# A change to a kernel

A Trainium2 kernel in raw Bass. Each change is traced through the code before it is run; then its result is given, and at the end why.

## The inputs

From the reference program:

~~~python
D_MODEL = 2048
BATCH = 1
SEQ = 256
DEPTH = 2
D_MIX = D_MODEL
RET_HEADS = 4
RET_DIM = D_MIX // 4
RET_HEAD_DIM = RET_DIM // RET_HEADS
RET_CHUNK = 128
ROPE_BASE = 10000.0
HG_HEADS = 4
HG_DIM = D_MIX // 4
HG_HEAD_DIM = HG_DIM // HG_HEADS
HG_CHUNK = 64
M_DIM = D_MIX - RET_DIM - HG_DIM
M_HEAD_DIM = 64
M_HEADS = M_DIM // M_HEAD_DIM
M_GROUPS = 2
M_STATE = 128
M_CONV = 4
M_CHUNK = 128
M_CONV_DIM = M_DIM + 2 * M_GROUPS * M_STATE
D_FF = 4 * D_MODEL
DEEPNORM_ALPHA = (2 * DEPTH) ** 0.25
DEEPNORM_BETA = (8 * DEPTH) ** -0.25
LN_EPS = 1e-5
RMS_EPS = 1e-6
N_ADA = 6
IN_SPLITS = (RET_DIM, RET_DIM, RET_DIM, RET_DIM,
             HG_DIM, HG_DIM, HG_DIM, HG_DIM,
             M_DIM, M_CONV_DIM, M_HEADS)
IN_COLS = 4 * RET_DIM + 4 * HG_DIM + M_DIM + M_CONV_DIM + M_HEADS
kernel_name = "hymba_style_ret_hgrn2_ssd_deepnorm_adaln"
_drawn_inputs = setup_inputs
def setup_inputs(seed: int = 0) -> dict:
    key = jax.random.key(seed)
    ks = jax.random.split(key, 20)
    f32 = jnp.float32
    nrm = lambda k, shp, s: jax.random.normal(k, shp, f32) * s
    dt0 = jnp.exp(jax.random.uniform(ks[12], (DEPTH, M_HEADS), f32, math.log(1e-3), math.log(1e-1)))
    return {
        "x": nrm(ks[0], (BATCH, SEQ, D_MODEL), 1.0),
        "c": nrm(ks[1], (BATCH, D_MODEL), 1.0),
        "positions": jnp.tile(jnp.arange(SEQ, dtype=jnp.int32)[None], (BATCH, 1)),
        "lb_logits": nrm(ks[2], (DEPTH, HG_DIM), 0.1),
        "w_in": nrm(ks[3], (DEPTH, D_MODEL, IN_COLS), D_MODEL ** -0.5),
        "w_out": nrm(ks[4], (DEPTH, D_MIX, D_MODEL), D_MIX ** -0.5 * DEEPNORM_BETA),
        "w_ada": nrm(ks[5], (DEPTH, D_MODEL, N_ADA * D_MODEL), 0.3 * D_MODEL ** -0.5),
        "b_ada": nrm(ks[6], (DEPTH, N_ADA * D_MODEL), 0.02),
        "ln_g": 1.0 + nrm(ks[7], (DEPTH, 2, D_MODEL), 0.02),
        "ln_b": nrm(ks[8], (DEPTH, 2, D_MODEL), 0.02),
        "hg_norm_w": 1.0 + nrm(ks[9], (DEPTH, HG_DIM), 0.02),
        "m_conv_w": nrm(ks[10], (DEPTH, M_CONV, M_CONV_DIM), M_CONV ** -0.5),
        "m_conv_b": nrm(ks[11], (DEPTH, M_CONV_DIM), 0.02),
        "m_dt_bias": dt0 + jnp.log(-jnp.expm1(-dt0)),
        "m_a_log": jnp.log(jax.random.uniform(ks[13], (DEPTH, M_HEADS), f32, 1.0, 16.0)),
        "m_d": 1.0 + nrm(ks[14], (DEPTH, M_HEADS), 0.02),
        "m_norm_w": 1.0 + nrm(ks[15], (DEPTH, M_DIM), 0.02),
        "w1": nrm(ks[16], (DEPTH, D_MODEL, D_FF), D_MODEL ** -0.5),
        "w2": nrm(ks[17], (DEPTH, D_FF, D_MODEL), D_FF ** -0.5 * DEEPNORM_BETA),
    }
def setup_inputs(seed=0):
    import zlib
    import numpy as np
    out = dict(_drawn_inputs(seed))
    spreads = {}
    factors = {'lb_logits': 5.962, 'hg_norm_w': 8.0, 'm_conv_b': 5.687, 'm_d': 8.0, 'm_norm_w': 7.327}
    for name, (base, spread) in spreads.items():
        noise = np.random.default_rng([zlib.crc32(name.encode()), seed]).standard_normal(out[name].shape)
        drawn = base * np.exp(spread * noise) if base else spread * noise
        out[name] = __import__('jax').numpy.asarray(drawn.astype(out[name].dtype))
    for name, factor in factors.items():
        out[name] = (out[name] * factor).astype(out[name].dtype)
    return out
~~~

## The kernel

This version passes the check below. Parts that the changes do not touch are left out, as marked.

~~~python
import math
from contextlib import ExitStack
import numpy as np
import concourse.bass as bass
from concourse import mybir
ALU = mybir.AluOpType
ACT = mybir.ActivationFunctionType
AX = mybir.AxisListType
F32 = mybir.dt.float32
F32R = mybir.dt.float32r
BF16 = mybir.dt.bfloat16
I32 = mybir.dt.int32
ds = bass.ds
P = 128
D = 2048
SEQ = 256
DEPTH = 2
KT = D // P
DFF = 4 * D
IN_COLS = 6672
UW = 1024
# ... lines 22 to 28 stand in the diff
POOL_END = FF0 * KT - 8
BY_POOL = [[n for n in range(7, POOL_END) if n % 4 == 3 or (n % 4 == 1 and n // KT in (2, 3, 4, 7))],
           [n for n in range(2 * KT, 5 * KT) if n % 4 == 3 or (n % 4 == 1 and n // KT in (3, 4))]]
# ... lines 32 to 47 stand in the diff
C1 = 6.28125
C2 = 0.001934814453125
C3 = TWO_PI - C1 - C2
MAGIC = 1.5 * 2.0 ** 23
K_ID, K_ML, K_TRI, K_DG = 0, 128, 128 + 9 * 128, 128 + 9 * 128 + 384
K_KEEP = K_DG + 1024
# ... lines 54 to 60 stand in the diff
    k = np.zeros((P, K_ALL), np.float32)
    k[:, K_ID:K_ID + P] = np.eye(P)
# ... lines 63 to 81 left out
def hybrid_trunk(nc, x, c, positions, lb_logits, w_in, w_out, w_ada, b_ada, ln_g, ln_b, hg_norm_w,
                 m_conv_w, m_conv_b, m_dt_bias, m_a_log, m_d, m_norm_w, w1, w2, consts, out):
    with ExitStack() as ctx:
        place = {"at": (nc.sbuf_base + 63) // 64 * 64}
        def sb(name, shape, dt=F32, at=None):
            size = int(np.prod(shape[1:])) * (2 if dt == BF16 else 4)
            if at is None:
                at = place["at"]
                place["at"] += (size + 31) // 32 * 32
            t = nc.alloc_sbuf_tensor_at(name, shape, dt, offset=at)
            return t
# ... lines 93 to 105 left out
        ACC = sb("ACC", [P, UW])
        K = sb("K", [P, K_KEEP])
# ... lines 108 to 111 left out
        ADA = sb("ADA", [P, DEPTH * 96])
# ... lines 113 to 115 left out
        MD = sb("MD", [P, DEPTH * 16])
        DTB = sb("DTB", [16, DEPTH])
# ... lines 118 to 127 stand in the diff
        cCB = sb("cCB", [P, 12])
        cCW = sb("cCW", [P, 4, 12])
# ... lines 130 to 149 left out
        def W(name, kb, shape, dt=F32):
            return sb(name, shape, dt, at=w_at + kb * KB)
# ... lines 152 to 155 left out
        V = W("V", 20, [P, 2, 512])
        SG = W("SG", 24, [P, 2, 512])
# ... lines 158 to 179 left out
        RSG = W("RSG", 12, [P, 2, 512])
# ... lines 181 to 183 left out
        RO = W("RO", 28, [P, 2, 512])
        ZS = W("ZS", 20, [P, 2, 1024])
        JUNK = W("JUNK", 16, [P, 8, P])
        TX = W("TX", 0, [P, 4, SEQ])
# ... lines 188 to 195 stand in the diff
        PACC = [[ACC, W("ACC2", 24, [P, UW])], [W("ACC3", 28, [P, UW]), W("ACC4", 4, [P, UW])]]
        RAW2 = sb("RAW2", [P, PRO_SLOTS - RAW_SLOTS, UW], at=t2h_at)
        ST = W("ST", 0, [P, 3, P])
        LMs = W("LMs", 8, [P, 1024])
        FREQ = W("FREQ", 12, [P, 64])
# ... lines 201 to 210 left out
        class Signal:
            def __init__(self, name, per=0, first=0):
                self.sem = ctx.enter_context(nc.semaphore(name))
                self.per, self.first = per, first
            def at(self, layer, count):
                return self.first + layer * self.per + count
# ... lines 217 to 221 left out
        unit_done = Signal("unit_done", NUNIT, W_SLOTS)
        set_free = Signal("set_free", 7)
        ada_in = [Signal(f"ada_in{i}", 16 * 96) for i in range(2)]
        ada_mac = Signal("ada_mac", 192, 64 + 2)
        ada_sum = Signal("ada_sum", 12, 4)
        ada_cols = Signal("ada_cols", 12, 4)
# ... lines 228 to 233 left out
        t2_T = Signal("t2_T", 3)
        t2_hi = Signal("t2_hi", 16)
        t2_ready = Signal("t2_ready", 16)
# ... lines 237 to 245 left out
        hg_e = Signal("hg_e", 8)
# ... lines 247 to 278 left out
        m_sq = Signal("m_sq", 1)
# ... lines 280 to 284 left out
        r_sm = Signal("r_sm", 4)
# ... lines 286 to 294 stand in the diff
        ln_norm = Signal("ln_norm", 6)
        ln_mul = Signal("ln_mul", 6)
        ff_relu = Signal("ff_relu", 32)
        ff_sq = Signal("ff_sq", 32)
# ... lines 299 to 329 left out
        x_r = x.rearrange("b (r p) n -> p (b r) n", p=P)
# ... lines 331 to 336 stand in the diff
        HG_EARLY = (1, 5)
        M_CUM, M_ARG = [3, 4, 5, 6, 7, 8, 10, 11], [4, 5, 6, 7, 8, 9, 11, 12]
        M_MUL, M_Y = [5, 6, 7, 8, 9, 10, 12, 13], [6, 7, 8, 9, 11, 12, 13, 14]
        def ada_bank(p):
            return 1 if p < 4 else 3
        def width(p):
            return 528 if p == 3 else UW
        def bank(p, b):
# ... lines 345 to 350 stand in the diff
            return a + 1 + 2
# ... lines 352 to 370 left out
        def bc(ap, shape):
            return ap.broadcast_to(shape)
        block = ctx.enter_context(nc.Block())
        @block.sync
        def _(sp):
            def ada_load(a):
# ... lines 377 to 383 stand in the diff
                if layer == 0 and n < RAW_SLOTS:
                    sp.wait_ge(ada_mac.sem, 2 + 64 - PRO_SLOTS + n + 1)
                else:
                    sp.wait_ge(unit_done.sem, unit_done.at(layer, n + 1) - RAW_SLOTS)
                w = src.shape[1]
                sp.dma_start(RAW[:, slot, 0:w], src).then_inc(raw_in[slot].sem, 16)
            for a in range(64):
                if a >= PRO_SLOTS:
                    sp.wait_ge(ada_mac.sem, a - PRO_SLOTS + 3)
                dst, arrived = pro_slot(a)
# ... lines 394 to 423 left out
        def _(pool):
# ... lines 425 to 439 left out
            def add_y(layer, k, half):
                for b in range(4):
                    r, col = b // 2, half * UW + (b % 2) * 512
                    pool.wait_ge(gated.sem, gated.at(layer, k + b + 1))
                    xc = X[:, r, col:col + 512]
                    pool.tensor_tensor(xc, xc, Y4[:, b, :], ALU.add).then_inc(x_add.sem, 1)
            def last_add(layer, k):
                for c in range(2):
                    pool.wait_ge(gated.sem, gated.at(layer, k + c + 1))
                    xc = X[:, 1, UW + c * 512:UW + (c + 1) * 512]
                    pool.tensor_tensor(xc, xc, Y4[:, 2 + c, :], ALU.add).then_inc(x_last.sem, 1)
            def load_ln(layer, s):
                pool.dma_start(LNG[:, :], ln_g_r[ds(layer * 2 + s, 1), :].squeeze(0).partition_broadcast(P)
# ... lines 453 to 458 stand in the diff
                        pool.wait_ge(x_ready.sem, x_ready.at(layer, 4 * s + 1))
                    pool.wait_ge(ln_mul.sem, ln_mul.at(layer, 3 * s + ch))
                    xc = X[:, :, ch * 512:(ch + 1) * 512]
                    pool.tensor_tensor(xc, xc, bc(LNB[:, ch * 512:(ch + 1) * 512].unsqueeze(1), [P, 2, 512]),
                                       ALU.add).then_inc(x_ready.sem, 1)
            for layer in range(DEPTH):
                link.start(layer)
                for p in range(FF0):
                    for kt in range(KT):
# ... lines 468 to 470 left out
                        if p in (2, 3) and kt in HG_X1:
# ... lines 472 to 477 left out
                            pool.tensor_tensor(E2[:, i % 2, 0:7, :], E2[:, i % 2, 0:7, :],
                                               bc(kk.unsqueeze(1), [P, 7, P]), ALU.mult).then_inc(hg_ek.sem, 1)
# ... lines 480 to 505 left out
                        if at in ((5, 4), (5, 8)):
                            r = kt // 4 - 1
                            if r == 0:
                                pool.wait_ge(set_free.sem, set_free.at(layer, 5))
# ... lines 510 to 517 left out
                            pool.tensor_tensor(qh[:, :, 0, :], ah[:, :, 0, :], bh[:, :, 1, :], ALU.subtract)
                            ins = pool.tensor_tensor(qh[:, :, 1, :], bh[:, :, 0, :], ah[:, :, 1, :], ALU.add)
                            if r == 0:
                                link(ins)
                            else:
# ... lines 523 to 535 stand in the diff
                        if by_pool(layer, n + AHEAD):
# ... lines 537 to 539 left out
                            pool.tensor_tensor(WL[:, k, 0:w], RAW[:, k, 0:w],
# ... lines 541 to 546 stand in the diff
                for ch in range(4):
# ... lines 548 to 557 left out
        def _(act):
# ... lines 559 to 611 left out
            def t2_chunk(layer, which, p, banks, kt0, count0, weights=None):
                act.wait_ge(t2_T.sem, t2_T.at(layer, which))
                for i, b in enumerate(banks):
                    kt, k = kt0 + 2 * i, count0 + 2 * i
                    if k >= 6:
                        act.wait_ge(t2_ready.sem, t2_ready.at(layer, k - 2))
# ... lines 618 to 622 left out
            def layer_norm_rows(layer, s, then=None):
                rsqrt(layer, 4 + s, 2)
                act.wait_ge(rs_out.sem, rs_out.at(layer, 4 + s))
                for ch in range(1, 4):
                    for r in range(2):
                        xc = X[:, r, ch * 512:(ch + 1) * 512]
                        ins = act.activation(xc, xc, ACT.Identity, bias=NMR[:, r:r + 1], scale=RR[:, r:r + 1])
# ... lines 630 to 640 stand in the diff
                if p == 0:
                    act.activation(QT[:, 0:2, :], bank(0, 0)[:, :], ACT.Copy)
                    act.activation(QT[:, 2:4, :], bank(0, 1)[:, :], ACT.Copy)
                    act.activation(EQ[:, 0:4, :], bank(0, 2)[:, :], ACT.Sigmoid)
                    ins = act.activation(EQ[:, 4:8, :], bank(0, 3)[:, :], ACT.Sigmoid)
                elif p in (1, 5):
                    val, gate = (V, SG) if p == 1 else (RVv, RSG)
# ... lines 648 to 658 left out
                elif p == 4:
                    act.wait_ge(t2_ready.sem, t2_ready.at(layer, 4))
# ... lines 661 to 682 left out
            for layer in range(DEPTH):
                link.start(layer)
                h_chunk(layer, 0, 0)
                for p in range(FF0):
                    for kt in range(KT):
# ... lines 688 to 766 left out
                        if at == (6, 4):
# ... lines 768 to 771 left out
                            act.activation(RKT[:, 2:4, :], work(6, 3)[:, :], ACT.Copy).then_inc(r_Te.sem, 1)
# ... lines 773 to 783 left out
                        if at == (7, 3):
# ... lines 785 to 788 left out
                            ins.then_inc(m_sq.sem, 1)
# ... lines 790 to 798 stand in the diff
                for g in range(GROUPS):
                    def relu_square(s, b):
                        k, kt = g * 8 + 4 * s + b, 8 * s + 2 * b
                        if b == 0:
                            act.wait_ge(unit_done.sem, unit_done.at(layer, KT * (FF0 + g * 4 + s + 1)))
                            act.wait_ge(x_add.sem, x_add.at(layer, 8 + g * 8))
                        if s or b >= 2:
                            act.wait_ge(ff_sq.sem, ff_sq.at(layer, k - 1))
                        act.activation(R[:, b % 2, :], bank(FF0 + s, b)[:, :], ACT.Relu).then_inc(ff_relu.sem, 1)
                        act.wait_ge(ff_relu.sem, ff_relu.at(layer, k + 1))
                        act.activation(T2h[:, kt:kt + 2, :], R[:, b % 2, :], ACT.Square).then_inc(ff_hi.sem, 1)
                    for m in range(4 * KT):
# ... lines 811 to 815 left out
                        if s == 0 and kt in (3, 7, 11):
                            if g < 1:
# ... lines 818 to 831 stand in the diff
        def _(dve):
            link = Order(dve, order["dve"])
            tt, ts, stt = dve.tensor_tensor, dve.tensor_scalar, dve.scalar_tensor_tensor
            def ada_mul(a):
# ... lines 836 to 838 left out
                if k == 0:
                    dve.wait_ge(ada_sum.sem, q)
                    ins = ts(ACC[:, :], w, CT[:, 0:1], None, ALU.mult)
                else:
                    dve.wait_ge(ada_mac.sem, ada_added(a - 1))
                    ins = stt(ACC[:, :], w, CT[:, k:k + 1], ACC[:, :], ALU.mult, ALU.add)
                ins.then_inc(ada_mac.sem, 1)
# ... lines 846 to 855 stand in the diff
                    ins = ts(ANG[:, r, :], FREQ[:, :], POSF[:, r:r + 1], None, ALU.mult)
                dve.wait_ge(pro_pt.sem, 1)
                lb0, lb1 = PT[:, T_LB:T_LB + 4], PT[:, T_LB + 4:T_LB + 8]
                link(tt(LMX[:, :], lb0, lb1, ALU.max))
                tt(LX[:, 0:4], lb0, LMX[:, :], ALU.subtract)
                tt(LX[:, 4:8], lb1, LMX[:, :], ALU.subtract).then_inc(pro_dve.sem, 1)
# ... lines 862 to 865 left out
                ts(ANG[:, :, :], ANG[:, :, :], 3.1415925, -3.1415925, ALU.min, ALU.max).then_inc(pro_dve.sem, 1)
# ... lines 867 to 933 left out
            def layer_norm_rows(layer, s, stats, units=(), then=None):
# ... lines 935 to 938 left out
                ts(RV[:, 0:2], MV[:, :, 1], LN_EPS, None, ALU.add).then_inc(rs_in.sem, 1)
# ... lines 940 to 945 left out
                stt(NMR[:, :], MV[:, :, 0], -1.0, RR[:, 0:2], ALU.mult, ALU.mult).then_inc(rs_out.sem, 1)
# ... lines 947 to 950 left out
                for ch in range(1, 4):
                    dve.wait_ge(ln_norm.sem, ln_norm.at(layer, 3 * s + ch))
                    xc = X[:, :, ch * 512:(ch + 1) * 512]
                    tt(xc, xc, bc(LNG[:, ch * 512:(ch + 1) * 512].unsqueeze(1), [P, 2, 512]), ALU.mult
                       ).then_inc(ln_mul.sem, 1)
                    if ch == 1 and then:
# ... lines 957 to 973 stand in the diff
                        col = UW + c * 512
                        tt(Y4[:, 2 * r + c, :], bank(p, 2 * r + c)[:, :], GB[:, col:col + 512], ALU.mult
                           ).then_inc(gated.sem, 1)
                for c in range(2):
                    xc = X[:, 0, UW + c * 512:UW + c * 512 + 512]
                    dve.wait_ge(gated.sem, gated.at(layer, k + c + 3))
                    tt(xc, xc, Y4[:, c, :], ALU.add).then_inc(x_add.sem, 2)
            def sub_layer_cols(layer, s):
# ... lines 982 to 992 stand in the diff
                    sh = 3 - tap
                    ins = stt(dst[:, j, sh:SEQ], src[:, j, 0:SEQ - sh], cCW[:, tap, t:t + 1], dst[:, j, sh:SEQ],
                              ALU.mult, ALU.add)
# ... lines 996 to 999 left out
            def hg_mask(layer, i, p):
# ... lines 1001 to 1008 left out
                dve.tensor_reduce(SM[:, :], MS[:, :, :].rearrange("p l i -> p i l"), AX.X, ALU.add
                                  ).then_inc(hg_sm.sem, 1)
            for n in range(W_SLOTS):
                lo_split(0, n)
# ... lines 1013 to 1019 stand in the diff
                dve.tensor_copy(cMNW[:, :], PT[:, ds(layer * 8 + T_MNW, 8)])
                dve.tensor_copy(cCW[:, :, :], PT[:, ds(layer * 48 + T_CW, 48)])
                dve.tensor_copy(cLB[:, :], LBT[:, ds(layer * 4, 4)])
                dve.tensor_copy(cOML[:, :], OML[:, ds(layer * 4, 4)])
# ... lines 1024 to 1027 left out
                for p in range(FF0):
                    for kt in range(KT):
# ... lines 1030 to 1032 left out
                            lo_split(layer, n + AHEAD)
                        if p == 0 and kt in (3, 7, 11):
# ... lines 1035 to 1041 stand in the diff
                                fh = EQ[:, 2 * h:2 * h + 2, :]
                                ts(fh, fh, cOML[:, h:h + 1], cLB[:, h:h + 1], ALU.mult, ALU.add
                                   ).then_inc(hg_f.sem, 1)
                            dve.wait_ge(hg_f.sem, hg_f.at(layer, 4))
                            ts(KTt[:, :, :], EQ[:, :, :], -1.0, 1.0, ALU.mult, ALU.add).then_inc(hg_k.sem, 1)
                        if p in (2, 3) and kt in HG_X1:
                            i = (p - 2) * 4 + HG_X1.index(kt)
                            h, t = divmod(i, 2)
                            dve.wait_ge(hg_e.sem, hg_e.at(layer, i + 1))
# ... lines 1051 to 1118 left out
                        if at == (7, 2):
                            dve.wait_ge(set_free.sem, set_free.at(layer, 7))
# ... lines 1121 to 1124 left out
                        if at == (7, 3):
                            dve.wait_ge(m_sq.sem, m_sq.at(layer, 1))
                            rms(layer, 3, 4, 512)
                            dve.wait_ge(rs_out.sem, rs_out.at(layer, 3))
                            for b in range(4):
                                xs = XS[:, b // 2, (b % 2) * 512:(b % 2 + 1) * 512]
                                ins = ts(xs, xs, RR[:, b:b + 1], None, ALU.mult)
# ... lines 1132 to 1147 stand in the diff
                    for m in range(4 * KT):
                        s, kt = divmod(m, KT)
                        n = FF0 * KT + g * 64 + m
                        if (g or m + AHEAD >= W_SLOTS) and n + AHEAD < NUNIT:
                            lo_split(layer, n + AHEAD)
                        if s == 0 and kt in (3, 7, 11):
                            if g < 1:
# ... lines 1155 to 1161 stand in the diff
                            b = kt - 1
                            dve.wait_ge(ff_relu.sem, ff_relu.at(layer, g * 8 + 4 * (s - 1) + b + 1))
                            if s == 2 or b >= 2:
                                dve.wait_ge(ff_ready.sem, ff_ready.at(layer, g * 8 + 4 * (s - 1) + b - 1))
                            stt(SQ[:, b % 2, :], bank(FF0 + s - 1, b)[:, :], 0.0, R[:, b % 2, :], ALU.max, ALU.mult
                                ).then_inc(ff_sq.sem, 1)
                        if s in (1, 2) and 2 <= kt <= 5:
                            b = kt - 2
                            dve.wait_ge(ff_hi.sem, ff_hi.at(layer, g * 8 + 4 * (s - 1) + b + 1))
                            dve.wait_ge(ff_sq.sem, ff_sq.at(layer, g * 8 + 4 * (s - 1) + b + 1))
                            t = 8 * (s - 1) + 2 * b
                            tt(T2l[:, t:t + 2, :], SQ[:, b % 2, :].rearrange("p (a b) -> p a b", a=2),
# ... lines 1174 to 1194 stand in the diff
                        lo_split(layer + 1, n)
                link.end("dve")
        @block.tensor
        def _(pe):
            mm, tr = pe.matmul, pe.transpose
            def ada_sums(mac_count, bank_ap):
                pe.wait_ge(ada_mac.sem, mac_count)
# ... lines 1202 to 1207 stand in the diff
            ins.then_inc(pro_T.sem, 1)
            for q in range(4):
                if q:
                    pe.wait_ge(ada_cols.sem, q)
                else:
                    pe.wait_ge(pro_in.sem, 16 * 7)
                pe.wait_ge(ada_mac.sem, 16 * (q + 1) + 2)
# ... lines 1215 to 1222 left out
                ins.then_inc(ada_sum.sem, 1)
            pe.wait_ge(ada_cols.sem, 4)
# ... lines 1225 to 1235 left out
            def unit(layer, n, m, p, kt, left, kind, first, last):
# ... lines 1237 to 1246 left out
                else:
                    tiles = 4 if kind == "bc" else 8
                    for j in range(tiles):
                        dst = bank(p, j // 2)[:, (j % 2) * SEQ:(j % 2 + 1) * SEQ]
# ... lines 1251 to 1270 left out
            def hg_scores(layer, i, p):
# ... lines 1272 to 1279 left out
                if t == 1:
                    if i in HG_EARLY:
                        pe.wait_ge(hg_e.sem, hg_e.at(layer, i + 2))
# ... lines 1283 to 1295 left out
            def rows_to_t2(src, bank_of, n):
                for j in range(n):
                    for r in range(2):
# ... lines 1299 to 1311 stand in the diff
                    if p == 1:
                        pe.wait_ge(hT_hi.sem, hT_hi.at(layer, 16))
                    if p >= 2:
                        pe.wait_ge(set_free.sem, set_free.at(layer, p - 1))
# ... lines 1316 to 1321 left out
                    if p == 5:
                        pe.wait_ge(m_sm.sem, m_sm.at(layer, 2))
# ... lines 1324 to 1339 stand in the diff
                            pe.wait_ge(hT_ready.sem, hT_ready.at(layer, kt + 1))
# ... lines 1341 to 1346 left out
                        if p in (2, 3) and kt in HG_X:
# ... lines 1348 to 1350 left out
                            if i in (0, 4):
                                pe.wait_ge(set_free.sem, set_free.at(layer, p))
# ... lines 1353 to 1355 left out
                        if at in HG_O:
                            if at == (4, 4):
                                pe.wait_ge(set_free.sem, set_free.at(layer, 4))
# ... lines 1359 to 1371 left out
                        if at == (4, 11):
                            pe.wait_ge(xs_rows.sem, xs_rows.at(layer, 2))
                            pe.wait_ge(dt_cum.sem, dt_cum.at(layer, 1))
                            for r in range(2):
                                for w, src in enumerate((DTT, CUM)):
                                    c0 = (2 * r + w) * 16
# ... lines 1378 to 1380 left out
                        if at in ((4, 12), (4, 13)):
# ... lines 1382 to 1386 left out
                            b_ = work(4, 3 if gr == 0 else 0)
# ... lines 1388 to 1417 left out
                        if at == (6, 3):
                            pe.wait_ge(set_free.sem, set_free.at(layer, 6))
                            pe.wait_ge(r_rot.sem, r_rot.at(layer, 1))
                            for w in range(2):
                                for h in range(4):
                                    for t in range(2):
                                        c0 = w * 512 + h * P
# ... lines 1425 to 1447 left out
                        if at == (7, 8):
# ... lines 1449 to 1456 stand in the diff
                        else:
                            left, lk = (HTh, HTl), kt
                        unit(layer, n, n, p, lk, left, kind, kt == 0, kt == KT - 1)
                        if n in ADA_DUE[layer]:
                            b_ = ada_bank(p)
                            if p == 1:
                                pe.wait_ge(set_free.sem, set_free.at(layer, 1))
                            if p == 2:
                                pe.wait_ge(hg_e.sem, hg_e.at(layer, 4))
                            if p == 5:
                                pe.wait_ge(m_arg.sem, m_arg.at(layer, 8))
                            if p == 7:
# ... lines 1469 to 1482 stand in the diff
                                pe.wait_ge(ff_sq.sem, ff_sq.at(layer, g * 8 + 4 * (s - 1)))
# ... lines 1484 to 1488 left out
                        if s == 0:
# ... lines 1490 to 1517 stand in the diff
    import concourse.bacc as _bacc
# ... lines 1519 to 1522 left out
    for name in _INS + ["consts"]:
        a = constants() if name == "consts" else np.ascontiguousarray(inputs[name])
        arrays[f"in_{name}"] = a
        args.append(nc.dram_tensor(f"in_{name}", a.shape, mybir.dt.from_np(a.dtype), kind="ExternalInput").ap())
    args.append(nc.dram_tensor("out_0", (1, SEQ, D), F32, kind="ExternalOutput").ap())
# ... lines 1528 to 1530 left out
~~~

## The check

Each version is built for the chip and then run in the instruction-level simulator with its race detector on. The run must end, and the outputs must be finite and agree with the reference within bounds. A version can fail by a data race, a semaphore race, a deadlock, NaN or inf, wrong values, a read of memory that it has not written, or a refusal by the build. The simulator fills memory that was never written with NaN and refuses most reads of bytes that still belong to an earlier tile.

## Change 1, to the kernel above

~~~diff
--- before.py
+++ after.py
@@ -22,7 +22,7 @@
 RAW_SLOTS, W_SLOTS = 10, 6
 PRO_SLOTS = 16
 AHEAD = 4
-ADA_LAG = 4
+ADA_LAG = 6
 NPASS = 25
 NUNIT = NPASS * KT
 FF0 = 9
@@ -32,16 +32,18 @@
 GROUPS = 4
 ALPHA = (2 * DEPTH) ** 0.25
 LN_EPS, RMS_EPS = 1e-5, 1e-6
-ADA_PLAN = [[(4, 0, 20), (5, 24, 44), (6, 48, 68), (7, 72, 92), (8, 96, 116), (9, 120, 140),
-             (10, 144, 166), (11, 166, 185), (12, 185, 204), (13, 208, 230), (14, 230, 249), (15, 249, 268),
-             (16, 272, 300), (17, 304, 332), (18, 336, 364), (19, 368, 396)],
-            [(20, 0, 20), (21, 22, 44), (22, 84, 116), (23, 117, 140)]]
+ADA_SEQ = [0, 1, 2, 3, 6, 7, 8, 9, 4, 5, 10, 11, 12, 13, 14, 15, 18, 19, 20, 21, 16, 17, 22, 23]
+ADA_POS = {q: s for s, q in enumerate(ADA_SEQ)}
+ADA_PLAN = [[(6, 0, 18), (7, 19, 33), (8, 34, 46), (9, 80, 96), (4, 97, 114), (5, 115, 137),
+             (10, 144, 168), (11, 169, 195), (12, 196, 218), (13, 219, 248), (14, 249, 270),
+             (15, 271, 294), (18, 295, 318), (19, 319, 342), (20, 343, 366), (21, 367, 392)],
+            [(16, 84, 114), (17, 115, 137), (22, 144, 168), (23, 169, 195)]]
 ADA_AT = [{}, {}]
 ADA_DUE = [{due: q for q, _, due in plan} for plan in ADA_PLAN]
 for plan, at_ in zip(ADA_PLAN, ADA_AT):
     for q_, n0, due in plan:
         for k_ in range(16):
-            at_.setdefault(n0 + k_ * (due - n0) // 16, []).append(16 * q_ + k_)
+            at_.setdefault(n0 + k_ * (due - n0) // 16, []).append(16 * ADA_POS[q_] + k_)
 COL0 = [2048, 3072, 5120, 6144, 0, 1024, 4096]
 OUT_ORDER = [4, 5, 6, 7, 0, 1, 2, 3] + list(range(8, 16))
 TWO_PI = 2 * math.pi
@@ -54,7 +56,7 @@
 K_LM, K_FREQ = K_KEEP, K_KEEP + 1024
 K_ALL = K_FREQ + 64
 T_C, T_HGW, T_CB, T_MNW, T_CW, T_LB = 192, 208, 216, 240, 256, 352
-LINKS = {"act": 0, "dve": 65, "pool": 7}
+LINKS = {"act": 0, "dve": 59, "pool": 7}
 def constants():
     t = np.arange(P)[:, None]
     r = np.arange(P)[None, :]
@@ -118,10 +120,6 @@
         NA = sb("NA", [16, DEPTH])
         SC = sb("SC", [P, 2, KT])
         SH = sb("SH", [P, 2, KT])
-        GC = sb("GC", [P, KT])
-        GCh = sb("GCh", [P, KT], F32R)
-        GCl = sb("GCl", [P, KT], F32R)
-        IDR = sb("IDR", [P, P], F32R)
         cLB = sb("cLB", [P, 4])
         cOML = sb("cOML", [P, 4])
         cHGW = sb("cHGW", [P, 4])
@@ -188,8 +186,8 @@
         TM = {1: W("TM1", 20, [P, 4, SEQ]), 2: W("TM2", 8, [P, 4, SEQ])}
         TM[3] = TM[2]
         HJ = W("HJ", 0, [P, P])
-        GB = W("GB", 8, [P, D])
-        LNG = W("LNG", 16, [P, D])
+        LNG = W("LNG", 8, [P, D])
+        GB = W("GB", 16, [P, D])
         LNB = W("LNB", 24, [P, D])
         Y4 = W("Y4", 0, [P, 4, 512])
         R, SQ = Y4[:, 0:2, :], Y4[:, 2:4, :]
@@ -286,9 +284,7 @@
         r_o = Signal("r_o", 1)
         r_oe = Signal("r_oe", 1)
         r_rows = Signal("r_rows", 1)
-        g_cols = Signal("g_cols", 3)
-        g_bc = Signal("g_bc", 3)
-        g_ready = Signal("g_ready", 3)
+        gb_in = [Signal(f"gb_in{i}", 32) for i in range(2)]
         gated = Signal("gated", 40)
         x_add = Signal("x_add", 40)
         ln_gb_in = Signal("ln_gb_in", 64)
@@ -331,6 +327,7 @@
         out_r = out.rearrange("b (r p) n -> p (b r) n", p=P)
         ident = K[:, K_ID:K_ID + P]
         ones = K[:, K_TRI + P:K_TRI + P + 1]
+        ones_all = K[:, K_TRI + P:K_TRI + 2 * P]
         HG_X, HG_X1, HG_S, HG_M = [2, 5, 8, 11], [3, 6, 9, 12], [6, 9, 12, 15], [7, 10, 13, 15]
         HG_O = [(2, 8), (2, 11), (2, 14), (3, 4), (3, 8), (3, 11), (3, 14), (4, 4)]
         CONV = [(3, 4), (3, 5), (3, 7), (3, 8), (3, 10), (3, 11), (3, 13), (3, 14)]
@@ -345,6 +342,10 @@
             return PB[4 * (p % 2) + b]
         def work(p, b):
             return PB[4 * (1 - p % 2) + b]
+        def is_gate(q):
+            return q % 12 // 2 in (2, 5)
+        def cols_at(layer, q):
+            return ADA_POS[12 * layer + q] + 1
         def ada_arrived(a):
             return ada_in[a % 2].sem, 16 * ((a - 64) // 2 + 1)
         def ada_added(a):
@@ -377,7 +378,7 @@
                 q, k = divmod(a, 16)
                 if a >= 64 + 2:
                     sp.wait_ge(ada_mac.sem, ada_added(a - 2))
-                row, col = q // 12 * D + k * P, q % 12 * UW
+                row, col = ADA_SEQ[q] // 12 * D + k * P, ADA_SEQ[q] % 12 * UW
                 sp.dma_start(ADR[:, a % 2, :], w_ada_r[row:row + P, col:col + UW]).then_inc(ada_in[a % 2].sem, 16)
             def raw_load(layer, n, src):
                 slot = raw_slot(layer, n)
@@ -453,6 +454,10 @@
                                ).then_inc(ln_gb_in.sem, 16)
                 pool.dma_start(LNB[:, :], ln_b_r[ds(layer * 2 + s, 1), :].squeeze(0).partition_broadcast(P)
                                ).then_inc(ln_gb_in.sem, 16)
+            def load_gate_bias(layer, s, half):
+                pool.dma_start(GB[:, half * UW:(half + 1) * UW],
+                               b_ada[ds(layer, 1), (2 + 3 * s) * D + half * UW:(2 + 3 * s) * D + (half + 1) * UW
+                                     ].squeeze(0).partition_broadcast(P)).then_inc(gb_in[half].sem, 16)
             def ln_add(layer, s):
                 for ch in range(1, 4):
                     if ch == 1:
@@ -523,13 +528,17 @@
                                 ins.then_inc(r_rot.sem, 1)
                         if at == (6, 10):
                             pool.wait_ge(r_oe.sem, r_oe.at(layer, 1))
+                            load_gate_bias(layer, 0, 0)
                             link(pool.tensor_tensor(RO[:, :, :], RO[:, :, :], RSG[:, :, :], ALU.mult))
                             pool.wait_ge(rs_out.sem, rs_out.at(layer, 2))
                             ro8 = RO[:, :, :].rearrange("p t (h d) -> p (t h) d", d=P)
                             pool.tensor_tensor(ro8, ro8, bc(RR[:, 0:8].unsqueeze(2), [P, 8, P]), ALU.mult
                                                ).then_inc(r_rows.sem, 1)
-                        if at == (7, 10):
-                            pool.wait_ge(t2_T.sem, t2_T.at(layer, 3))
+                        if at == (7, 5):
+                            pool.wait_ge(m_sq.sem, m_sq.at(layer, 1))
+                            load_gate_bias(layer, 0, 1)
+                        if at == (7, 12):
+                            pool.wait_ge(t2_ready.sem, t2_ready.at(layer, 16))
                             load_ln(layer, 0)
                         if at == (8, 2):
                             add_y(layer, 0, 0)
@@ -541,6 +550,9 @@
                                                WH[:, wh_slot(layer, m), 0:w].bitcast(F32), ALU.subtract
                                                ).then_inc(lo_pool.sem, 1)
                 last_add(layer, 4)
+                pool.wait_ge(gated.sem, gated.at(layer, 8))
+                for half in range(2):
+                    load_gate_bias(layer, 1, half)
                 ln_add(layer, 0)
                 pool.wait_ge(x_ready.sem, x_ready.at(layer, 4))
                 load_ln(layer, 1)
@@ -630,11 +642,6 @@
                     ins.then_inc(ln_norm.sem, 1)
                     if ch == 1 and then:
                         then()
-            def gate_rows(layer, k, p, parts):
-                act.wait_ge(g_bc.sem, g_bc.at(layer, k))
-                for i, b in enumerate(parts):
-                    ins = act.activation(GB[:, b * 512:(b + 1) * 512], work(p, i)[:, :], ACT.Copy)
-                ins.then_inc(g_ready.sem, 1)
             def evacuate(layer, p):
                 act.wait_ge(unit_done.sem, unit_done.at(layer, KT * (p + 1)))
                 halves = [(r, h) for r in range(2) for h in range(2)]
@@ -790,9 +797,6 @@
                             rsqrt(layer, 3, 4)
                         if at == (7, 9):
                             t2_chunk(layer, 3, 7, (0, 1, 2, 3), 8, 8, cMNW)
-                        if at == (7, 13):
-                            act.wait_ge(t2_ready.sem, t2_ready.at(layer, 16))
-                            gate_rows(layer, 1, 7, range(4))
                 for n in range(FF0 * KT + AHEAD, FF0 * KT + W_SLOTS):
                     hi_split(layer, n)
                 layer_norm_rows(layer, 0, lambda: h_chunk(layer, 1, 0))
@@ -818,14 +822,9 @@
                                 h_chunk(layer, 1, (kt + 1) // 4)
                         if s in (1, 2) and 1 <= kt <= 4:
                             relu_square(s - 1, kt - 1)
-                        if m == 39:
-                            if g < 1:
-                                gate_rows(layer, 2, FF0 + s, (0, 1))
                     if g == GROUPS - 1 and layer < DEPTH - 1:
                         for n in range(W_SLOTS):
                             hi_split(layer + 1, n)
-                    if g < 1:
-                        gate_rows(layer, 3, FF0 + 3, (2, 3))
                 layer_norm_rows(layer, 1)
                 link.end("act")
         @block.vector
@@ -846,10 +845,22 @@
             def ada_out(sum_count, col, bank_ap):
                 dve.wait_ge(ada_sum.sem, sum_count)
                 tt(ADA[:, ds(col, 8)], bank_ap[:, 0:8], PT[:, ds(col, 8)], ALU.add).then_inc(ada_cols.sem, 1)
+            def gate_out(q, p):
+                layer, s, half = q // 12, q % 12 // 6, q % 2
+                dve.wait_ge(ada_sum.sem, ADA_POS[q] + 1)
+                dve.wait_ge(gb_in[half].sem, gb_in[half].at(layer, 16 * (s + 1)))
+                for h in range(2):
+                    gb = GB[:, half * UW + h * 512:half * UW + (h + 1) * 512]
+                    ins = stt(gb, work(p, 2 + h)[:, :], 1.0, gb, ALU.add, ALU.add)
+                ins.then_inc(ada_cols.sem, 1)
+            def conditioning_out(q, p, b):
+                if is_gate(q):
+                    gate_out(q, p)
+                else:
+                    ada_out(ADA_POS[q] + 1, q * 8, work(p, b))
             def tables():
                 dve.wait_ge(pro_in.sem, 16 * 7)
                 dve.wait_ge(pro_st.sem, 16 * 9)
-                dve.tensor_copy(IDR[:, :], K[:, 0:P])
                 dve.tensor_copy(LM[:, :], LMs[:, :])
                 link(dve.tensor_copy(POSF[:, :], POSI[:, :]))
                 for r in range(2):
@@ -957,17 +968,17 @@
                         then()
                         for n in units:
                             lo_split(layer, n)
-            def gate_y(layer, p, k, half, passes, ready):
+            def gate_y(layer, p, k, half, passes, gate):
                 dve.wait_ge(unit_done.sem, passes)
-                dve.wait_ge(g_ready.sem, g_ready.at(layer, ready))
+                dve.wait_ge(ada_cols.sem, cols_at(layer, gate))
                 if k:
                     dve.wait_ge(x_add.sem, x_add.at(layer, k))
                 for b in range(4):
                     col = half * UW + (b % 2) * 512
                     tt(Y4[:, b, :], bank(p, b)[:, :], GB[:, col:col + 512], ALU.mult).then_inc(gated.sem, 1)
-            def last_gate_y(layer, p, k, passes, ready):
+            def last_gate_y(layer, p, k, passes, gate):
                 dve.wait_ge(unit_done.sem, passes)
-                dve.wait_ge(g_ready.sem, g_ready.at(layer, ready))
+                dve.wait_ge(ada_cols.sem, cols_at(layer, gate))
                 dve.wait_ge(x_add.sem, x_add.at(layer, k))
                 for r in (1, 0):
                     for c in range(2):
@@ -982,11 +993,6 @@
                 a0 = layer * 96 + 48 * s
                 ts(SC[:, s, :], ADA[:, ds(a0 + 16, 16)], 1.0, None, ALU.add)
                 dve.tensor_copy(SH[:, s, :], ADA[:, ds(a0, 16)]).then_inc(cols_set.sem, 1)
-            def gate_cols(layer, k, a0, c0, n):
-                g, hi = GC[:, c0:c0 + n], GCh[:, c0:c0 + n]
-                link(ts(g, ADA[:, ds(layer * 96 + a0 + c0, n)], 1.0, None, ALU.add))
-                link(dve.tensor_copy(hi, g))
-                tt(GCl[:, c0:c0 + n], g, hi.bitcast(F32), ALU.subtract).then_inc(g_cols.sem, 1)
             def conv(layer, src, dst, j, t, last):
                 dve.wait_ge(cv_in.sem, cv_in.at(layer, t + 1))
                 for tap in (2, 1, 0):
@@ -1013,7 +1019,7 @@
             ada_out(4, 24, PB[4])
             for layer in range(DEPTH):
                 link.start(layer)
-                dve.wait_ge(ada_cols.sem, ada_cols.at(layer, 0))
+                dve.wait_ge(ada_cols.sem, cols_at(layer, 3))
                 sub_layer_cols(layer, 0)
                 dve.tensor_copy(cHGW[:, :], PT[:, ds(layer * 4 + T_HGW, 4)])
                 dve.tensor_copy(cCB[:, :], PT[:, ds(layer * 12 + T_CB, 12)])
@@ -1035,7 +1041,7 @@
                             h_chunk(layer, 0, (kt + 1) // 4)
                         if n - 2 in ADA_DUE[layer]:
                             q = ADA_DUE[layer][n - 2]
-                            ada_out(q + 1, q * 8, work(p, ada_bank(p)))
+                            conditioning_out(q, p, ada_bank(p))
                         if at == (1, 3):
                             dve.wait_ge(set_free.sem, set_free.at(layer, 1))
                             for h in range(4):
@@ -1132,16 +1138,13 @@
                             ins.then_inc(m_rows.sem, 1)
                         if at == (7, 9):
                             t2_chunk(layer, 3, 8, 8, 8)
-                        if at == (7, 11):
-                            dve.wait_ge(ada_cols.sem, ada_cols.at(layer, 2))
-                            gate_cols(layer, 1, 32, 0, 16)
                         if at == (8, 1):
-                            gate_y(layer, 7, 0, 0, unit_done.at(layer, KT * (8)), 1)
+                            gate_y(layer, 7, 0, 0, unit_done.at(layer, KT * (8)), 4)
                         if at == (8, 8):
                             row_stats(layer, (0, 1), x_add.at(layer, 4))
-                dve.wait_ge(ada_cols.sem, ada_cols.at(layer, 6))
+                dve.wait_ge(ada_cols.sem, cols_at(layer, 9))
                 sub_layer_cols(layer, 1)
-                last_gate_y(layer, 8, 4, unit_done.at(layer, KT * FF0), 1)
+                last_gate_y(layer, 8, 4, unit_done.at(layer, KT * FF0), 5)
                 layer_norm_rows(layer, 0, row_stats(layer, (2, 3), x_add.at(layer, 8), 2),
                                 [FF0 * KT + AHEAD, FF0 * KT + AHEAD + 1], lambda: h_chunk(layer, 1, 0))
                 for g in range(GROUPS):
@@ -1155,7 +1158,7 @@
                                 h_chunk(layer, 1, (kt + 1) // 4)
                         if n - 2 in ADA_DUE[layer]:
                             q = ADA_DUE[layer][n - 2]
-                            ada_out(q + 1, q * 8, work(FF0 + s, 3))
+                            conditioning_out(q, FF0 + s, 3)
                         for a in ADA_AT[layer].get(n, ()):
                             ada_mul(a)
                         if s in (1, 2) and 1 <= kt <= 4:
@@ -1174,21 +1177,16 @@
                                T2h[:, t:t + 2, :].bitcast(F32), ALU.subtract).then_inc(ff_ready.sem, 1)
                         if m == 1:
                             if g > 0:
-                                gate_y(layer, FF0 + 3, g * 8 + 4, 1, unit_done.at(layer, KT * (g * 4 + FF0)), 3)
-                        if m in (34, 63):
-                            if g < 1:
-                                i = 0 if m == 34 else 1
-                                dve.wait_ge(ada_cols.sem, ada_cols.at(layer, 7 + i))
-                                gate_cols(layer, 2 + i, 80, 8 * i, 8)
+                                gate_y(layer, FF0 + 3, g * 8 + 4, 1, unit_done.at(layer, KT * (g * 4 + FF0)), 11)
                         if m == 49:
-                            gate_y(layer, FF0 + 2, g * 8 + 8, 0, unit_done.at(layer, KT * (g * 4 + FF0 + 3)), 2)
+                            gate_y(layer, FF0 + 2, g * 8 + 8, 0, unit_done.at(layer, KT * (g * 4 + FF0 + 3)), 10)
                         if m == 58:
                             if g > GROUPS - 2:
                                 row_stats(layer, (0, 1), x_add.at(layer, 36))
                     if g == GROUPS - 1 and layer < DEPTH - 1:
                         for n in range(AHEAD):
                             lo_split(layer + 1, n)
-                last_gate_y(layer, FF0 + 3, 36, unit_done.at(layer, KT * NPASS), 3)
+                last_gate_y(layer, FF0 + 3, 36, unit_done.at(layer, KT * NPASS), 11)
                 layer_norm_rows(layer, 1, row_stats(layer, (2, 3), x_add.at(layer, 40), 4))
                 if layer < DEPTH - 1:
                     for n in range(AHEAD, W_SLOTS):
@@ -1202,6 +1200,16 @@
                 for i in range(8):
                     ins = mm(bank_ap[:, i:i + 1], ACC[:, i * P:(i + 1) * P], ones, start=True, stop=True)
                 ins.then_inc(ada_sum.sem, 1)
+            def gate_sums(mac_count, p):
+                pe.wait_ge(ada_mac.sem, mac_count)
+                for h in range(2):
+                    ins = mm(work(p, 2 + h)[:, :], ones_all, ACC[:, h * 512:(h + 1) * 512], start=True, stop=True)
+                ins.then_inc(ada_sum.sem, 1)
+            def conditioning_sums(q, p, b):
+                if is_gate(q):
+                    gate_sums(16 * (ADA_POS[q] + 1) + 2, p)
+                else:
+                    ada_sums(16 * (ADA_POS[q] + 1) + 2, work(p, b))
             pe.wait_ge(pro_st.sem, 16 * 9)
             for j, rows in enumerate((P, P, 104)):
                 ins = tr(PB[0][:, j * P:j * P + rows], ST[0:rows, j, :], ident[0:rows, 0:rows])
@@ -1299,13 +1307,6 @@
                         ins = tr(bank_of(j // 2)[:, (j % 2) * SEQ + r * P:(j % 2) * SEQ + (r + 1) * P],
                                  src[:, r, j * P:(j + 1) * P], ident)
                 ins.then_inc(t2_T.sem, 1)
-            def gate_broadcast(layer, k, p, kts):
-                pe.wait_ge(g_cols.sem, g_cols.at(layer, k))
-                for i, kt in enumerate(kts):
-                    dst = work(p, i // 4)[:, (i % 4) * P:(i % 4 + 1) * P]
-                    mm(dst, bc(GCh[:, kt:kt + 1], [P, P]), IDR[:, :], start=True, stop=False)
-                    ins = mm(dst, bc(GCl[:, kt:kt + 1], [P, P]), IDR[:, :], start=False, stop=True)
-                ins.then_inc(g_bc.sem, 1)
             for layer in range(DEPTH):
                 for p in range(FF0):
                     kind = "bc" if p == 3 else "cols" if p in (0, 2) else "rows"
@@ -1324,16 +1325,15 @@
                         pe.wait_ge(dt_ready.sem, dt_ready.at(layer, 1))
                     if p == 6:
                         pe.wait_ge(m_ye.sem, m_ye.at(layer, 2))
-                        pe.wait_ge(ada_cols.sem, ada_cols.at(layer, 4))
                     if p == 7:
                         pe.wait_ge(t2_hi.sem, t2_hi.at(layer, 8))
                     if p == 8:
-                        pe.wait_ge(g_ready.sem, g_ready.at(layer, 1))
+                        pe.wait_ge(t2_hi.sem, t2_hi.at(layer, 16))
                     for kt in range(KT):
                         n = p * KT + kt
                         at = (p, kt)
                         if n - 3 in ADA_DUE[layer]:
-                            pe.wait_ge(ada_cols.sem, ADA_DUE[layer][n - 3] + 1)
+                            pe.wait_ge(ada_cols.sem, ADA_POS[ADA_DUE[layer][n - 3]] + 1)
                         if p == 0 and kt in (0, 2, 6, 10):
                             x_transpose(layer, 0, (kt + 2) // 4)
                         if p == 0:
@@ -1449,8 +1449,6 @@
                             pe.wait_ge(set_free.sem, set_free.at(layer, 7))
                             pe.wait_ge(m_rows.sem, m_rows.at(layer, 1))
                             rows_to_t2(XS, lambda b: work(7, b), 8)
-                        if at == (7, 12):
-                            gate_broadcast(layer, 1, 7, range(16))
                         if p >= 7:
                             pe.wait_ge(t2_ready.sem, t2_ready.at(layer, kt + 1 if p == 7 else 16))
                             left, lk = (T2h, T2l), OUT_ORDER[kt]
@@ -1469,14 +1467,14 @@
                                 pe.wait_ge(set_free.sem, set_free.at(layer, 7))
                             if p == 8:
                                 pe.wait_ge(gated.sem, gated.at(layer, 4))
-                            ada_sums(16 * (ADA_DUE[layer][n] + 1) + 2, work(p, b_))
+                            conditioning_sums(ADA_DUE[layer][n], p, b_)
                 for g in range(GROUPS):
                     for m in range(4 * KT):
                         s, kt = divmod(m, KT)
                         p = FF0 + s
                         if kt == 0:
                             if s == 0:
-                                pe.wait_ge(ada_cols.sem, ada_cols.at(layer, 6))
+                                pe.wait_ge(ada_cols.sem, cols_at(layer, 5))
                             if s < 2:
                                 pe.wait_ge(gated.sem, gated.at(layer, g * 8 + 4 + 4 * s))
                             else:
@@ -1490,28 +1488,22 @@
                             pe.wait_ge(hT_ready.sem, hT_ready.at(layer, 16 + kt + 1))
                         if s == 2 and kt % 2 == 0:
                             pe.wait_ge(ff_ready.sem, ff_ready.at(layer, g * 8 + kt // 2 + 1))
-                        if m == 38:
-                            if g < 1:
-                                pe.wait_ge(ff_sq.sem, ff_sq.at(layer, 8))
-                                gate_broadcast(layer, 2, p, range(8))
                         left = (HTh, HTl) if s < 2 else (T2h, T2l)
                         unit(layer, g * 64 + FF0 * KT + m, m, p, kt, left, "cols" if s < 2 else "rows",
                              kt == 0, kt == KT - 1)
                         n = FF0 * KT + g * 64 + m
                         if n in ADA_DUE[layer]:
-                            if s == 1:
+                            if s == 0:
+                                pe.wait_ge(gated.sem, gated.at(layer, g * 8 + 8))
+                            elif s == 1:
                                 pe.wait_ge(ff_sq.sem, ff_sq.at(layer, g * 8 + 4))
                             elif s == 2:
                                 pe.wait_ge(ff_sq.sem, ff_sq.at(layer, g * 8 + 8))
                             else:
                                 pe.wait_ge(gated.sem, gated.at(layer, g * 8 + 12))
-                            ada_sums(16 * (ADA_DUE[layer][n] + 1) + 2, work(p, 3))
+                            conditioning_sums(ADA_DUE[layer][n], p, 3)
                         if n - 3 in ADA_DUE[layer]:
-                            pe.wait_ge(ada_cols.sem, ADA_DUE[layer][n - 3] + 1)
-                        if m == 63:
-                            if g < 1:
-                                gate_broadcast(layer, 3, p, range(8, 16))
-                                pe.wait_ge(g_ready.sem, g_ready.at(layer, 3))
+                            pe.wait_ge(ada_cols.sem, ADA_POS[ADA_DUE[layer][n - 3]] + 1)
 _INS = ["x", "c", "positions", "lb_logits", "w_in", "w_out", "w_ada", "b_ada", "ln_g", "ln_b", "hg_norm_w",
         "m_conv_w", "m_conv_b", "m_dt_bias", "m_a_log", "m_d", "m_norm_w", "w1", "w2"]
 def kernel(**inputs):
~~~

### Trace

1. Hunks in order.
 - ADA_LAG goes 4→6 (its uses are not printed). ADA_SEQ, ADA_POS and a new ADA_PLAN appear; ADA_AT stores positions.
 - LINKS dve goes 65→59.
 - GC, GCh, GCl and IDR are removed.
 - LNG moves to kb 8 and GB to kb 16.
 - g_cols, g_bc and g_ready are removed; gb_in[2] (32 per layer) is added.
 - ones_all = K columns K_TRI+128..+256. is_gate and cols_at are added.
 - ada_load takes its row and column from ADA_SEQ.
 - Pool gets load_gate_bias at (6,10), (7,5) and after last_add; load_ln moves to (7,12).
 - ACT loses gate_rows. DVE gets gate_out, and the gate_y waits change.
 - PE gets gate_sums; the waits at p==6, p==8, g start and m==63 change.

2. Sequence. ADA_SEQ holds 0,1,2,3,6,7,8,9,4,5,10..15,18..21,16,17,22,23, which is 24 distinct values. Positions: 4→8, 5→9, 6→4, 7→5, 8→6, 9→7, 18→16, 19→17, 20→18, 21→19, 16→20, 17→21. Plan 0 lists 6,7,8,9,4,5,10..15,18..21 and plan 1 lists 16,17,22,23, both in position order. The due units rise: 18,33,46,96,114,137,168,195,218,248,270,294,318,342,366,392, then 114,137,168,195. NUNIT=400, so 392+3 is still in the loop.

3. Multiply order. Are all 16 multiplies of a chunk issued before its due unit? The last k=15 falls at n0+15*(due-n0)//16. For (7,19,33) that is 19+13=32, and for (8,34,46) it is 34+11=45. The next plan starts at due+1: 19 after 18, 34 after 33, 97 after 96. ACC is rewritten at k==0 after `dve.wait_ge(ada_sum.sem, q)`, where q is now the position, which matches the count of earlier sums. DVE order: at n=due+2 it runs conditioning_out, while the multiply at due+1 waits for the sum, which PE issues at due. PE at due waits for ada_mac to reach 16*(pos+1)+2. No cycle arises there.

4. Prologue. Four quarters q=0..3 go through 64 loads; `ada_out(4, 24, PB[4])` is the fourth. The prologue sources of pro_slot and row loads for a<64 use q 0..3, equal to ADA_SEQ[0..3]. cols_at(0,3)=4 agrees with the old ada_cols.at(0,0)=4.

5. Layer values. cols_at(1,3): q=15, position 15, so 16. The old at(1,0)=16 is equal. q 12..15 are due by 294 in layer 0. cols_at(layer,9): layer 0 gives position 7, so 8; layer 1 has q=21, position 19, so 20. sub_layer_cols(layer,1) reads ADA columns a0+16 and a0..a0+15, which are q 6..9. In layer 0 these are due by 96, and in layer 1 q=18..21 are due in layer 0 by 392. Good. cols_at(layer,4): layer 0 gives 9 and layer 1 gives 21. The chunk-5 value gives 10 and 22; 10 and 11 give 11, 12 and 23, 24.

6. is_gate: q%12//2 in (2,5) picks 4,5,10,11,16,17,22,23. Columns q*1024 in w_ada cover 2D..3D for 4 and 5, and 5D..6D for 10 and 11. load_gate_bias takes (2+3s)*D. Equal. The gate is 1+sum+b: `stt(gb, work, 1.0, gb, ALU.add, ALU.add)`. It has one PSUM input and one SBUF input, so it is legal.

7. gate_sums uses stationary ones_all [128,128] and moving ACC [128,512], so each output row is the column sum. Is ones_all all ones? K_TRI spans 384 columns, with K_TRI+128 used as ones. K_DG begins at K_TRI+384, so K_TRI+128..256 is the middle block of a 384-wide strip. The constants lines are left out. The column K_TRI+P alone was known to be all ones. A 384-wide strip with an upper-triangular block at 0 followed by ones at 128..255 fits a two-chunk cumulative sum over 256 rows; the third block cannot be settled and is not used by ones_all. The printed lines neither confirm nor refute it. The matmul is fp32, the same dtypes as ada_sums.

8. Banks for gates. work(p,2) and work(p,3) are written; conditioning_sums' b_ is not used for gates. Layer 0: q=4 due 114 → (7,2); q=5 due 137 → (8,9). Layer 1: q=16 due 114 and q=17 due 137, the same places.
 - At (7,2) PE waits set_free.at(layer,7) and writes banks 2,3 of the work set, which pass 6 used and which its evacuation freed. Other work(7,·) users are rows_to_t2 at (7,8) into banks 0..3. DVE's gate_out runs at n=116=(7,4), and PE waits on ada_cols at n=117=(7,5), before (7,8). Closed.
 - DVE at (7,4) waits gb_in[0] ≥ 16, loaded by Pool at (6,10), and ada_sum.
 - At (8,9) `pe.wait_ge(gated.sem, gated.at(layer, 4))` runs, and the four Y4 multiplies have read bank(7,·)=work(8,·). gate_out runs at (8,11), PE waits at (8,12). Group 0 starts with bank(9,·), which is that same set, after cols_at(layer,5).

9. FF gates. q=10 due 168: 168-144=24, so s=1, kt=8. The bank is work(10,2..3) = bank(9,2..3). The wait `ff_sq.at(layer, g*8+4)` means all four squares' DVE reads are done. ff_sq waits on ff_relu, so the ACT reads are done too. q=11 due 195: m=51, s=3, kt=3. It waits gated ≥ g*8+12 = 12, the gate_y at m==49, whose four multiplies read bank(11,·)=work(12,·). DVE consumes at m=53 and PE waits at m=54. Group 1 (g=1) s=0 writes bank(9), which is the opposite parity of bank(12), so work(12). It comes after m=54. Closed.

10. First use of q=10: DVE gate_out at n=170, m=26. GB half 0 was read by layer-s=0 gates and reloaded by Pool after `gated.at(layer, 8)`. Half 0 readers are gate_y (8,1), gated 1–4. Half 1 readers are last_gate_y, gated 5–8. last_add already waits for 5 and 6. Pool then reloads both halves, and gb_in reaches 32·layer+32 at second use. at(layer,16*(s+1)) gives 16 and 32. Both halves are issued before ln_add, so no dependence on DVE beyond gated 8. Fine.

11. Other dues in the FF part. 218: m=74 → g=1, m=10, s=0, kt=10; q=12, columns, bank work(9,3)=bank(12,3). The new wait is `gated.at(layer, g*8+8)` = 16. Gate_y at DVE m==1 with g>0 has k=g*8+4=12, producing gated 13..16. So it is satisfied once bank 12 is read. 248: g=1, m=40, s=2, kt=8; wait ff_sq.at(16), the s=1 squares at DVE m 33..36. 270: g=1, m=62, s=3, waits gated 20. 294: g=2, m=22, s=1, kt=6, waits ff_sq 20; DVE squares at kt 1..4 of s=1. 318: g=2, m=46, s=2. 342: g=3, m=6, s=0, kt=6; gated 32. 366: m=30, s=1. 392: m=56, s=3; gated 36, from gate_y at m==49 with k=32. All are issued earlier by DVE.

12. Does s=0 or s=1 of the next pass overwrite bank 3 before conditioning_out? 270 is m=62, its out at n=272, and PE waits at n=273, which is g=2, m=1. Bank(9,3) is in the set of work(12,3)! work(12,3)=PB[4*(1-0)+3]=PB[7], and bank(9,3)=PB[4*1+3]=PB[7]. PE at g=2, m=0 runs unit(... "cols", start) for pass 9, whose 8 tiles write all four banks, j//2=3 included, so PB[7]. The sum for m=62 is at PB[7], with DVE reading it at n=272 (m=0). The guard `pe.wait_ge(ada_cols.sem, ...)` comes after the unit at n=273.

13. Is there any other wait before that unit? At kt==0, s==0 PE waits cols_at(layer,5)=10 and `gated.at(layer, g*8+4)`=20 at g=2. Both were met before the sum. hT waits are long met. raw/lo_split waits on the unit's weights: DVE at n=271 issues lo_split(275), which does not cover n=272's ada_out. In DVE order conditioning_out for 272 follows lo_split(276). PE's unit 272 needs only lo part 272, issued at 268. So nothing printed orders ada_out's read of PB[7] before the pass-9 matmul at n=272.

14. Correction check of arithmetic: g=1 starts at 144+64=208, so 270-208=62, s=3, kt=14, p=12. Next g=2 starts at 272. The old plan's ends (268, 300, 332, 364, 396) were all four or more units from the pass end, and 249 and 185 sat mid-pass; 204 gave m=60, kt=12, with the wait at 207. So 270 is new in crossing. Other new dues: 46 is (2,14), with out at 48 and wait at 49; p=2's work is set 1, and pass 3 uses bank(3)=set 1. ada_bank(2)=1, so PB[5]. Pass 3 "bc" has 4 tiles: j//2 = 0,1, so PB[5] is written at n=48. Before pass 3, `pe.wait_ge(set_free.sem, set_free.at(layer, 2))` covers evacuation of pass 1 only. The old 44 was (2,12), waited at 47.
 318: 318-272=46, s=2, kt=14, p=11. work(11,3)=PB[3]; the out is at 320 in s=3, whose bank(12,3)=PB[3] is written by unit 320. "rows" also fills four banks. 366: m=30, s=1, kt=14, p=10, work=PB[7]; s=2 p=11 writes PB[7] at 368. Several crossings share one shape.

15. Can a later DVE item hold PE at 320? For s=3, kt==0 PE has a wait on `ff_sq.at(layer, g*8+4*(s-1))`, long issued at m 33..36 by DVE. So PE may reach unit 320 while DVE's read at n=320 is outstanding. At 48 PE waits set_free 2 and possibly unseen lines 1316-1321. The case at 272 has only a handful of unseen lines (1484-1488) at kt==0. PE runs ahead of DVE by up to AHEAD units, as allowed by lo parts. The start matmul overwrites the sum before the read, unordered, and the same bank is touched by two engines.

16. Remaining space: GB at kb 16..24, LNG at 8..16, LNB 24..32. At (6,10) GB half 0 is kb 16..20; JUNK shares 16..20 and RSG 12..20. RSG [P,2,512] at kb 12 is 4 KiB, so 12..16. JUNK at 16..20 is used by rms squares; Pool waits r_oe, after retention's evacuation. The m_sq square activations at (7,3) have an unseen output, possibly ZS 20..28 or JUNK. Half 1 at 20..24 waits m_sq. LNG at 8..16 waits t2_ready 16. Not settled by printed lines.

17. Weighing. The gate arithmetic, counters and bias reloads agree. The faults are the PSUM crossings at dues 46, 270, 318 and 366, where the overwriting unit precedes the wait three units later. The first met is 46→48 in layer 0; the clearest is 270→272. A race detector is expected to report the unordered read and write of one bank. The unseen waits around pass starts are the remaining doubt.

Verdict before the run: it fails with a data race (chance of passing: 27 in 100).

### Result

The version deadlocked.

~~~text
DeadlockException: Deadlock detected!
simulate(): machine quiescent with 8 timeline(s) still parked — deadlock:
  Core 0: PE waits for ACT, ACT waits for PE.
  Core 0: PE is stuck at I-11410 (EventSemaphore, just before kernel.py:1201): hg_e (Sem144) is 0 and must be >= 4. ACT I-3217 (Activation, kernel.py:718) would add 1, but comes 1 instruction after I-3216, where ACT is stuck; 15 more instructions would add to it.
  Core 0: ACT is stuck at I-3216 (Activation, kernel.py:717): hg_x (Sem143) is 0 and must be >= 1. PE I-11423 (Matmult, kernel.py:1278) would add 1, but comes 12 instructions after I-11410, where PE is stuck; 15 more instructions would add to it.
  Core 0: SP is stuck at I-421 (DMACopy, kernel.py:382): ada_mac (Sem123) is 98 and must be >= 99. DVE I-6918 (TensorScalarPtr, kernel.py:840) would add 1, but DVE is stuck at it; 287 more instructions would add to it.
  Core 0: DVE is stuck at I-6918 (TensorScalarPtr, kernel.py:840): ada_sum (Sem124) is 5 and must be >= 6. PE I-11418 (Matmult, kernel.py:1201) would add 1, but comes 8 instructions after I-11410, where PE is stuck; 18 more instructions would add to it.
  Core 0: PL is stuck at I-2557 (EventSemaphore, just before kernel.py:483): hg_eq (Sem145) is 0 and must be >= 1. DVE I-6925 (TensorTensor, kernel.py:1059) would add 1, but comes 4 instructions after I-6918, where DVE is stuck; 15 more instructions would add to it.
~~~

## Trying a fix

PE is parked before its sums at kernel.py:1201, wanting `hg_e` 4 with the value 0; ACT wants `hg_x` 1, which PE adds 12 instructions after I-11410. `ada_sum` is 5, so the sixth sum is meant: chunk 7, due 33, which is (2, 1). The `p == 2` branch waits for four `hg_e` counts, yet `HG_X` starts at kt 2. The line `(7, 19, 33)` set this off; the old due 44 followed kt 11. One repair is to take dues that fit each pass's bank guard; skipping the wait would leave `work(2, 1)` open to the scores. Due 96 has no `p == 6` wait for pass 5's evacuation. Dues 46, 270, 318 and 366 are read only as the next pass writes. All move to guarded places, and the first gates to 116.

~~~diff
--- before.py
+++ after.py
@@ -35,8 +35,8 @@
 ADA_SEQ = [0, 1, 2, 3, 6, 7, 8, 9, 4, 5, 10, 11, 12, 13, 14, 15, 18, 19, 20, 21, 16, 17, 22, 23]
 ADA_POS = {q: s for s, q in enumerate(ADA_SEQ)}
-ADA_PLAN = [[(6, 0, 18), (7, 19, 33), (8, 34, 46), (9, 80, 96), (4, 97, 114), (5, 115, 137),
-             (10, 144, 168), (11, 169, 195), (12, 196, 218), (13, 219, 248), (14, 249, 270),
-             (15, 271, 294), (18, 295, 318), (19, 319, 342), (20, 343, 366), (21, 367, 392)],
-            [(16, 84, 114), (17, 115, 137), (22, 144, 168), (23, 169, 195)]]
+ADA_PLAN = [[(6, 0, 18), (7, 21, 44), (8, 46, 68), (9, 70, 92), (4, 97, 116), (5, 117, 137),
+             (10, 144, 168), (11, 169, 195), (12, 196, 218), (13, 219, 248), (14, 249, 268),
+             (15, 271, 294), (18, 295, 316), (19, 319, 342), (20, 343, 364), (21, 367, 392)],
+            [(16, 84, 116), (17, 117, 137), (22, 144, 168), (23, 169, 195)]]
 ADA_AT = [{}, {}]
 ADA_DUE = [{due: q for q, _, due in plan} for plan in ADA_PLAN]
~~~

At 44 all four pass-2 `HG_X` steps lie behind PE, so `hg_e` can reach 4. Dues 44, 68, 92 and 116 served the passing version, and every due in the feed-forward part now has its read and its wait inside the pass. The multiplies stay in position order, and the last still falls at 390. The risk is what the early stop hid: the new homes of `GB` and `LNG` over `JUNK` and other tiles, whose uses are left out, and `ones_all`. Chance of passing: 66 in 100.

The patched version passed the check.

The run confirms that the deadlock is gone and shows no other failure under this plan; the patched version was not run on a chip. The patch cures the fault and gives up the earlier dues of chunks 7 and 8. The moves off 96, 46, 270, 318, 366 and 114 were not tested alone. "Dues 46, 270, 318 and 366 are read" is wrong: `conditioning_out` reads the other bank set. "Open to the scores" guesses at left-out lines.

## Why change 1 failed

The deciding rule follows from code and message: a wait must not stand ahead of its own cause on one in-order engine. Before the change the only pass-2 due lay after all four HG_X steps, which protected the `hg_e` wait. Due 34 alone would still come before the fourth step. A chip would hang too: the Trainium skill's page "Debugging Trainium Hangs" names unsatisfiable semaphore waits as a cause.

The trace in hindsight. Step 3 went wrong. It listed due 33, then closed with "No cycle arises there" after comparing only ada_mac and ada_sum. The guard by pass in front of `ada_sums` was assumed reachable, though divmod(33, 16) gives (2, 1). Steps 8 to 11 tested guards for gate chunks and for dues from 218 on, never for 18, 33, 46 or 96. Step 14 took up 46 only for its crossing.

Step 3 also says the next plan starts at due+1, which fails after 46 (next 80) and 137 (next 144).

The crossings named in step 17 (46, 270, 318, 366) were never reached, since the deadlock comes first. Their unit numbers recount correctly: the out comes at due+2 and the PE wait at due+3, while the next pass starts at due+2. Steps 12 to 15, and step 17 with them, are false about the bank that DVE reads, though. `conditioning_out` takes the pass of the current n, not of n-2, so after a crossing `work` gives the other bank set. For due 270 the sum goes to work(12,3) = PB[7], but DVE at n = 272 reads work(9,3) = PB[3]; for due 46 they are PB[5] and PB[1]. The code of change 1 therefore gives a read of the wrong bank, rather than the race on the sum's own bank that the trace describes. The patched version has none of the four: it uses 68, 268, 316 and 364 for those chunks, and each wait at due+3 falls inside the same pass.

Step 17 also leaves due 96 out of its faults. That is (6, 0), where the sum goes to work(6,3) = PB[7] = bank(5,3), a bank that pass 5 has just filled. The printed lines wait for `set_free.at(layer, 6)`, which marks pass 5's evacuation, only at (6, 3), so they leave the sum unordered with that evacuation; some lines at the start of pass 6 are left out. The deadlock comes before this point too, and the patch moves the due to 92.

To carry over. When a schedule table moves work to another unit, convert every new due to (pass, kt) and follow each guard ahead of that work back to what produces it. The producers may sit on other engines, but nothing that they need, directly or through a further wait, may come after the guard on the engine that waits. Do this before checking bank reuse.
